# Final combine stage reworked into groups of four token tiles, with its constants loaded early and its buffers moved

A Trainium2 kernel in raw Bass, reviewed for correctness before it was run.

## The reference

~~~python
import jax, jax.numpy as jnp
from jax import lax
import numpy as np
D_MODEL = 1024
BATCH = 1
SEQ = 1024
DEPTH = 1
D_MIX = D_MODEL
D_SGU = D_MIX // 2
SGU_HEADS = 8
SGU_HEAD_DIM = D_SGU // SGU_HEADS
SGU_CHUNK = 128
D_GLA = D_MIX - D_SGU
GLA_HEADS = 4
GLA_DK = D_GLA // 2
GLA_HEAD_K = GLA_DK // GLA_HEADS
GLA_HEAD_V = D_GLA // GLA_HEADS
GLA_GATE_RANK = 16
GLA_TAU = 16.0
GLA_CHUNK = 64
D_IN = 2 * D_SGU + 2 * GLA_DK + 2 * D_GLA + GLA_GATE_RANK
N_EXPERTS = 32
TOP_K = 4
D_EXPERT = D_MODEL
SWIGLU_LIMIT = 7.0
SWIGLU_ALPHA = 1.702
MOE_BLOCK = 128
EPS = 1e-6
kernel_name = "hybrid_sgu_gla_moe_block"
def rms_norm(x, g):
    xf = x.astype(jnp.float32)
    y = xf * lax.rsqrt(jnp.mean(xf * xf, axis=-1, keepdims=True) + EPS)
    return (y * g.astype(jnp.float32)).astype(x.dtype)
def spatial_gating(u, v, g_v, w_s, b_s):
    B, S, _ = u.shape
    N = S // SGU_CHUNK
    vh = rms_norm(v.reshape(B, S, SGU_HEADS, SGU_HEAD_DIM), g_v.reshape(SGU_HEADS, SGU_HEAD_DIM))
    vc = vh.reshape(B, N, SGU_CHUNK, SGU_HEADS, SGU_HEAD_DIM)
    w_causal = jnp.tril(w_s)
    sv = jnp.einsum('hts,bnshd->bnthd', w_causal, vc) + b_s.T[None, None, :, :, None]
    return (u.reshape(B, N, SGU_CHUNK, SGU_HEADS, SGU_HEAD_DIM) * sv).reshape(B, S, D_SGU)
def gated_linear_attention(q, k, v, log_a):
    B, S, H, dk = q.shape
    dv = v.shape[-1]
    N = S // GLA_CHUNK
    dt = q.dtype
    def chunk(t):
        return t.reshape(B, N, GLA_CHUNK, H, t.shape[-1]).transpose(0, 3, 1, 2, 4)
    qc, kc, vc = chunk(q) * (GLA_HEAD_K ** -0.5), chunk(k), chunk(v)
    bcum = jnp.cumsum(chunk(log_a).astype(jnp.float32), axis=3)
    blast = bcum[:, :, :, -1:, :]
    q_s = qc * jnp.exp(bcum).astype(dt)
    k_s = kc * jnp.exp(-bcum).astype(dt)
    k_dec = kc * jnp.exp(blast - bcum).astype(dt)
    scores = jnp.einsum('bhnid,bhnjd->bhnij', q_s, k_s)
    causal = jnp.tril(jnp.ones((GLA_CHUNK, GLA_CHUNK), dtype=bool))
    scores = jnp.where(causal, scores, jnp.zeros((), dt))
    intra = jnp.einsum('bhnij,bhnjv->bhniv', scores, vc)
    d_state = jnp.einsum('bhncd,bhncv->bhndv', k_dec, vc)
    decay = jnp.exp(blast[:, :, :, 0, :]).astype(d_state.dtype)
    def step(state, inp):
        dn, dsn = inp
        return dn[..., None] * state + dsn, state
    init = jnp.zeros((B, H, dk, dv), d_state.dtype)
    _, prev = lax.scan(step, init, (jnp.moveaxis(decay, 2, 0), jnp.moveaxis(d_state, 2, 0)))
    prev = jnp.moveaxis(prev, 0, 2)
    inter = jnp.einsum('bhncd,bhndv->bhncv', q_s, prev)
    o = intra + inter
    return o.transpose(0, 2, 3, 1, 4).reshape(B, S, H, dv)
def moe_ffn(xn, w_router, b_router, w_gate, b_gate, w_up, b_up, w_down, b_down):
    B, S, D = xn.shape
    T = B * S
    xt = xn.reshape(T, D)
    logits = (xt @ w_router + b_router).astype(jnp.float32)
    top_v, top_i = lax.top_k(logits, TOP_K)
    probs = jax.nn.softmax(top_v, axis=-1).astype(xn.dtype)
    TK = T * TOP_K
    flat_e = top_i.reshape(TK)
    flat_tok = jnp.repeat(jnp.arange(T, dtype=jnp.int32), TOP_K)
    flat_w = probs.reshape(TK)
    order = jnp.argsort(flat_e, stable=True)
    sorted_e = flat_e[order]
    counts = jnp.bincount(flat_e, length=N_EXPERTS)
    start = jnp.cumsum(counts) - counts
    padded = ((counts + MOE_BLOCK - 1) // MOE_BLOCK) * MOE_BLOCK
    pend = jnp.cumsum(padded)
    pstart = pend - padded
    dest = pstart[sorted_e] + (jnp.arange(TK, dtype=jnp.int32) - start[sorted_e])
    n_blocks = -(-TK // MOE_BLOCK) + N_EXPERTS
    P = n_blocks * MOE_BLOCK
    tok_buf = jnp.zeros((P,), jnp.int32).at[dest].set(flat_tok[order])
    w_buf = jnp.zeros((P,), xn.dtype).at[dest].set(flat_w[order])
    block_e = jnp.clip(jnp.searchsorted(pend, jnp.arange(n_blocks) * MOE_BLOCK, side='right'), 0, N_EXPERTS - 1)
    x_blocks = xt[tok_buf].reshape(n_blocks, MOE_BLOCK, D)
    def expert_block(args):
        xb, e = args
        g = jnp.minimum(xb @ w_gate[e] + b_gate[e], SWIGLU_LIMIT)
        u = jnp.clip(xb @ w_up[e] + b_up[e], -SWIGLU_LIMIT, SWIGLU_LIMIT)
        hdn = (u + 1.0) * (g * jax.nn.sigmoid(SWIGLU_ALPHA * g))
        return hdn @ w_down[e] + b_down[e]
    out = lax.map(expert_block, (x_blocks, block_e)).reshape(P, D)
    y = jnp.zeros((T, D), out.dtype).at[tok_buf].add(out * w_buf[:, None])
    return y.reshape(B, S, D)
def setup_inputs(seed: int = 0) -> dict:
    key = jax.random.key(seed)
    ks = jax.random.split(key, 26)
    f32 = jnp.float32
    L = DEPTH
    def nrm(k, shape, scale):
        return jax.random.normal(k, shape, f32) * scale
    def gain(k, shape):
        return 1.0 + 0.05 * jax.random.normal(k, shape, f32)
    return {
        "x": jax.random.normal(ks[0], (BATCH, SEQ, D_MODEL), f32),
        "c": jax.random.normal(ks[1], (BATCH, D_MODEL), f32),
        "w_ada": nrm(ks[2], (L, D_MODEL, 6 * D_MODEL), 0.5 * D_MODEL ** -0.5),
        "b_ada": nrm(ks[3], (L, 6 * D_MODEL), 0.02),
        "g_pre_mix": gain(ks[4], (L, D_MODEL)),
        "w_in": nrm(ks[5], (L, D_MODEL, D_IN), D_MODEL ** -0.5),
        "g_sgu_v": gain(ks[6], (L, D_SGU)),
        "w_s": nrm(ks[7], (L, SGU_HEADS, SGU_CHUNK, SGU_CHUNK), SGU_CHUNK ** -0.5),
        "b_s": gain(ks[8], (L, SGU_HEADS, SGU_CHUNK)),
        "w_gk2": nrm(ks[9], (L, GLA_GATE_RANK, GLA_DK), GLA_GATE_RANK ** -0.5),
        "b_gk": nrm(ks[10], (L, GLA_DK), 0.1),
        "g_gla_out": gain(ks[11], (L, GLA_HEAD_V)),
        "w_out": nrm(ks[12], (L, D_MIX, D_MODEL), D_MIX ** -0.5),
        "g_post_mix": gain(ks[13], (L, D_MODEL)),
        "g_pre_ffn": gain(ks[14], (L, D_MODEL)),
        "w_router": nrm(ks[15], (L, D_MODEL, N_EXPERTS), D_MODEL ** -0.5),
        "b_router": nrm(ks[16], (L, N_EXPERTS), 0.01),
        "w_gate": nrm(ks[17], (L, N_EXPERTS, D_MODEL, D_EXPERT), D_MODEL ** -0.5),
        "b_gate": nrm(ks[18], (L, N_EXPERTS, D_EXPERT), 0.01),
        "w_up": nrm(ks[19], (L, N_EXPERTS, D_MODEL, D_EXPERT), D_MODEL ** -0.5),
        "b_up": nrm(ks[20], (L, N_EXPERTS, D_EXPERT), 0.01),
        "w_down": nrm(ks[21], (L, N_EXPERTS, D_EXPERT, D_MODEL), D_EXPERT ** -0.5),
        "b_down": nrm(ks[22], (L, N_EXPERTS, D_MODEL), 0.01),
        "g_post_ffn": gain(ks[23], (L, D_MODEL)),
    }
def reference(x, c, w_ada, b_ada, g_pre_mix, w_in, g_sgu_v, w_s, b_s, w_gk2, b_gk, g_gla_out, w_out,
              g_post_mix, g_pre_ffn, w_router, b_router, w_gate, b_gate, w_up, b_up, w_down, b_down, g_post_ffn):
    B, S, _ = x.shape
    split_at = list(np.cumsum([D_SGU, D_SGU, GLA_DK, GLA_DK, D_GLA, D_GLA]))
    h = x
    for l in range(DEPTH):
        mods = jax.nn.silu(c) @ w_ada[l] + b_ada[l]
        shift1, scale1, gate1, shift2, scale2, gate2 = [m[:, None, :] for m in jnp.split(mods, 6, axis=-1)]
        n = rms_norm(h, g_pre_mix[l]) * (1.0 + scale1) + shift1
        proj = n @ w_in[l]
        u_s, v_s, q, k, v, r, g_low = jnp.split(proj, split_at, axis=-1)
        a_out = spatial_gating(jax.nn.gelu(u_s), jax.nn.gelu(v_s), g_sgu_v[l], w_s[l], b_s[l])
        log_a = jax.nn.log_sigmoid((g_low @ w_gk2[l] + b_gk[l]).astype(jnp.float32)) / GLA_TAU
        o = gated_linear_attention(q.reshape(B, S, GLA_HEADS, GLA_HEAD_K),
                                   k.reshape(B, S, GLA_HEADS, GLA_HEAD_K),
                                   v.reshape(B, S, GLA_HEADS, GLA_HEAD_V),
                                   log_a.reshape(B, S, GLA_HEADS, GLA_HEAD_K))
        o = rms_norm(o, g_gla_out[l]).reshape(B, S, D_GLA) * jax.nn.silu(r)
        mix = jnp.concatenate([a_out, o], axis=-1) @ w_out[l]
        h = h + gate1 * rms_norm(mix, g_post_mix[l])
        n2 = rms_norm(h, g_pre_ffn[l]) * (1.0 + scale2) + shift2
        f = moe_ffn(n2, w_router[l], b_router[l], w_gate[l], b_gate[l], w_up[l], b_up[l], w_down[l], b_down[l])
        h = h + gate2 * rms_norm(f, g_post_ffn[l])
    return h
_drawn_inputs = setup_inputs
def setup_inputs(seed=0):
    import zlib
    import numpy as np
    out = dict(_drawn_inputs(seed))
    spreads = {}
    factors = {'g_sgu_v': 3.391,
     'b_s': 2.865,
     'b_gk': 2.676,
     'g_gla_out': 2.751,
     'b_router': 2.708,
     'b_gate': 8.0,
     'b_up': 8.0,
     'b_down': 8.0,
     'g_post_ffn': 4.039}
    for name, (base, spread) in spreads.items():
        noise = np.random.default_rng([zlib.crc32(name.encode()), seed]).standard_normal(out[name].shape)
        drawn = base * np.exp(spread * noise) if base else spread * noise
        out[name] = __import__('jax').numpy.asarray(drawn.astype(out[name].dtype))
    for name, factor in factors.items():
        out[name] = (out[name] * factor).astype(out[name].dtype)
    return out
~~~

## The kernel before

This version passed the check below.

Parts that the change does not touch are left out, as marked.

~~~python
from contextlib import ExitStack
import concourse.bass as bass
from concourse import mybir
F32 = mybir.dt.float32
I32 = mybir.dt.int32
U32 = mybir.dt.uint32
ALU = mybir.AluOpType
ACT = mybir.ActivationFunctionType
AX_X = mybir.AxisListType.X
P = 128
D = 1024
KD = D // P
T = 1024
NT = T // P
DS = 512
SH, SHD = 8, 64
GH, GV = 4, 128
DK = 64
CH = 64
RANK = 16
DIN = 2576
E = 32
TOPK = 4
BLK = 3
CAP = BLK * P
NCHUNK = -(-T // CAP)
COLS = NCHUNK * BLK
TPITCH = 512
NCOL = (E + 1) * COLS
EMPTY = 1 << 20
NOVER = (NCHUNK - 1) * E
WIDTHS = [w for w in range(64, 320, 32) if w < CAP] + [CAP]
LIMIT = 7.0
ALPHA = 1.702
EPS = 1e-6
SPARE = KD * DIN
class Chain:
    def __init__(self, eng, sem):
        self.eng, self.sem, self.n = eng, sem, 0
    def restart(self):
        self.eng.sem_clear(self.sem)
        self.n = 0
    def settle(self):
        self.n += 1
        self.eng.sem_inc(self.sem, 1)
        self.eng.wait_ge(self.sem, self.n)
    def link(self, ins):
        self.n += 1
        ins.then_inc(self.sem, 1)
        self.eng.wait_ge(self.sem, self.n)
def hybrid_block(nc, a, out):
    ctx = ExitStack()
    with ctx:
        def sb(name, shape, dt=F32):
            return ctx.enter_context(nc.sbuf_tensor(name, shape, dt))
        def sem(name):
            return ctx.enter_context(nc.semaphore(name))
        def dram(name, shape, dt=F32):
            return nc.dram_tensor(name, shape, dt, kind="Internal").ap()
# ... lines 60 to 62 left out
        slot_dram = dram("slot_dram", (P * TPITCH, 1), I32)
        gate2_dram = dram("gate2_dram", (1, D))
        W = sb("W", [P, 6 * 4096])
        WO = sb("WO", [P, 8192])
        BIG = sb("BIG", [P, 6144])
# ... lines 68 to 136 left out
        AB = sb("AB", [P, 4, KD])
# ... lines 138 to 140 left out
        vs = sb("vs", [P, 3, SH])
        os_ = sb("os_", [P, 3, GH])
        ms = sb("ms", [P, 8])
        iotaE = sb("iotaE", [P, E])
        iotaEi = sb("iotaEi", [P, E], I32)
# ... lines 146 to 152 left out
        ex4 = sb("ex4", [P, TOPK])
        exsum = sb("exsum", [P, 2])
        oneh = sb("oneh", [P, TOPK, E])
        tmpk = sb("tmpk", [P, TOPK, E])
        chosen = sb("chosen", [P, E])
        csum = sb("csum", [P, E])
        cum = sb("cum", [P, E])
        rank = sb("rank", [P, TOPK])
        ranki = sb("ranki", [P, TOPK], I32)
        ia = sb("ia", [P, TOPK], I32)
        ib = sb("ib", [P, TOPK], I32)
        ic = sb("ic", [P, TOPK], I32)
        iab = sb("iab", [P, TOPK], I32)
        slot = sb("slot", [P, TOPK], I32)
        sslot = sb("sslot", [P, TOPK], I32)
        probs = sb("probs", [P, NT, TOPK])
        wden = sb("wden", [P, NT, E])
        pcur = sb("pcur", [P, TOPK])
        wcur = sb("wcur", [P, E])
        wdT = sb("wdT", [E, P])
        bgT = sb("bgT", [P, E, KD])
        buT = sb("buT", [P, E, KD])
        bcur = sb("bcur", [P, 2, KD])
        sidx = sb("sidx", [P, NCOL], I32)
        scol = sb("scol", [P, BLK], I32)
        scur = sb("scur", [P, BLK], I32)
        gcur = sb("gcur", [P, BLK], I32)
        cnti = sb("cnti", [1, E + 1], I32)
        overn = sb("overn", [1, NOVER], I32)
        overo = sb("overo", [1, NOVER], I32)
        overf = osq[0:1, 0:3 * NOVER].rearrange("p (a n) -> p a n", a=3)
        overt = sb("overt", [1, 1], I32)
        ps = [ctx.enter_context(nc.psum_tensor(f"ps{i}", [P, 512], F32)) for i in range(8)]
        T0, T1, R0, R1, QK, ZB, SG, OB = ps
        TD = ps[4:8]
        c_in = sem("c_in")
        c2_in = sem("c2_in")
        x_loaded = sem("x_loaded")
# ... lines 191 to 256 left out
        n2T_ready = sem("n2T_ready")
        lg_done = sem("lg_done")
        dif_ready = sem("dif_ready")
        ex_ready = sem("ex_ready")
# ... lines 261 to 268 left out
        psum_init = sem("psum_init")
        xgt_done = sem("xgt_done")
        xTa = sem("xTa")
        xTd = sem("xTd")
        gup_done = sem("gup_done")
        gup_free = sem("gup_free")
        g_ready = sem("g_ready")
        sig_ready = sem("sig_ready")
        hid_ready = sem("hid_ready")
        down_done = sem("down_done")
        yo_ready = sem("yo_ready")
        yo_free = sem("yo_free")
        moe_done = sem("moe_done")
        bd_in = sem("bd_in")
        wcur_ready = sem("wcur_ready")
        wdt_done = sem("wdt_done")
        wdT_ready = sem("wdT_ready")
        bias_done = sem("bias_done")
        f_ready = sem("f_ready")
        fstat = sem("fstat")
        g2_in = sem("g2_in")
        g2_ready = sem("g2_ready")
        prefill_in = sem("prefill_in")
        ada_in = [sem(f"ada_in{i}") for i in range(2)]
        win_in = [sem(f"win_in{i}") for i in range(2)]
        scattered = [sem(f"scattered{k}") for k in range(TOPK)]
        piece_in = [sem(f"piece_in{s}") for s in range(6)]
        xg_in = [sem(f"xg_in{b}") for b in range(BLK)]
        y_stored = [sem(f"y_stored{b}") for b in range(BLK)]
        y_in = [sem(f"y_in{i}") for i in range(2)]
        hb_in = [sem(f"hb_in{i}") for i in range(2)]
        o_ready = [sem(f"o_ready{i}") for i in range(2)]
        out_stored = [sem(f"out_stored{i}") for i in range(2)]
        oslot_free = [sem(f"oslot_free{i}") for i in range(2)]
        const_in = sem("const_in")
        N_CONST = 16
        ADA = [(m, half) for m in (1, 0, 2, 3, 4, 5) for half in (0, 1)]
        EARLY = 4
        def x_rows(t):
            return a["x"][0, bass.ds(t * P, P), :]
        def xrow(t):
            return xh[:, bass.ds(t % 3, 1), :].rearrange("p a d -> p (a d)")
        def rowbuf(t, j):
            return rows[:, bass.ds(t % 2, 1), j, :].rearrange("p a n -> p (a n)")
        def stage4(i):
            lo = i * 6144
            return W[:, lo:lo + 4096], W[:, lo + 4096:lo + 5120], W[:, lo + 5120:lo + 6144]
        gate2 = W[:, 12288:13312]
        badarow = W[:, 13312:14336]
        gfrow = W[:, 14336:15360]
        junk4 = W[:, 15360:16384]
        bdown = W[0:E, 16384:17408]
        def bcast_row(src, n):
            return src.rearrange("(o n) -> o n", o=1).broadcast_to((P, n))
        def overflow(eng, body):
            over = eng.value_load(overt[0:1, 0:1], min_val=0, max_val=NOVER)
            with eng.If(over > 0):
                with eng.Fori(0, NOVER) as j:
                    left = eng.value_load(overn[0:1, bass.ds(j, 1)], min_val=-T, max_val=T)
                    nth = eng.value_load(overo[0:1, bass.ds(j, 1)], min_val=0, max_val=NOVER)
                    with eng.If(left > 0):
                        body(j % E, j // E + 1, nth, left)
        block = ctx.enter_context(nc.Block())
        @block.sync
        def _(sp):
            sp.dma_start(ccol[:], a["c"].rearrange("b (p k) -> p (b k)", k=KD)).then_inc(c_in, 16)
            sp.dma_start(xh[:, 0, :], x_rows(0)).then_inc(x_loaded, 16)
            for dst, src in (
                    (nT, a["w_s"][0].rearrange("h t s -> t h s")),
                    (xn[0:SH, 0:P], a["b_s"][0]),
                    (xn[0:2, P:2 * P], a["b_gk"][0].rearrange("(a p) -> a p", a=2)),
                    (cat[0:E, :], a["b_gate"][0]),
                    (xh[0:E, 1, :], a["b_up"][0]),
                    (badac[:, 0:2, :], a["b_ada"][0, 0:2 * D].rearrange("(m p k) -> p m k", m=2, k=KD)),
                    (badac[:, 2:4, :], a["b_ada"][0, 3 * D:5 * D].rearrange("(m p k) -> p m k", m=2, k=KD)),
                    (gpre[:, 0, :], a["g_pre_mix"][0].rearrange("(p k) -> p k", k=KD)),
                    (gpre[:, 1, :], a["g_pre_ffn"][0].rearrange("(p k) -> p k", k=KD)),
                    (wgk[:], a["w_gk2"][0]),
                    (wr[:], a["w_router"][0].rearrange("(p k) e -> p k e", k=KD)),
                    (gv_row[:], bcast_row(a["g_sgu_v"][0], DS)),
                    (go_row[:], bcast_row(a["g_gla_out"][0], GV)),
                    (br[:], bcast_row(a["b_router"][0], E)),
                    (gate1[:], bcast_row(a["b_ada"][0, 2 * D:3 * D], D)),
                    (gprow, bcast_row(a["g_post_mix"][0], D))):
                sp.dma_start(dst, src).then_inc(const_in, 16)
            w_in_v = a["w_in"][0].rearrange("(p k) n -> p k n", k=KD)
            for n, (m, half) in enumerate(ADA):
                if n == EARLY:
                    for j, (lo, hi) in enumerate(((0, D), (D, DIN))):
# ... lines 358 to 366 left out
            for t in (1, 2):
                sp.wait_ge(x_loaded, 16 * t)
                sp.dma_start(xh[:, t, :], x_rows(t)).then_inc(x_loaded, 16)
            for half, buf in ((0, osq), (1, vsq)):
                sp.wait_ge(ada_evac, len(ADA) - 1 + half)
                sp.dma_start(gate2_dram[:, half * 512:(half + 1) * 512], buf[0:1, :]).then_inc(gate2_stored, 16)
            ch = Chain(sp, sp_c)
            def store(t):
                ch.restart()
                sp.wait_ge(h_ready, t + 1)
                ch.settle()
                sp.dma_start(h_dram[bass.ds(t * P, P), :], xrow(t)).then_inc(h_stored, 16)
                sp.wait_ge(n2_ready, t + 1)
                sp.dma_start(n2_dram[bass.ds(t * P, P), :], hn[:]).then_inc(n2_stored, 16)
                sp.wait_ge(n2_stored, t * 16 + 16)
                sp.sem_inc(hn_free, 1)
            sp.sem_inc(hn_free, 1)
            with sp.Fori(0, NT - 3) as t:
                store(t)
                sp.wait_ge(h_stored, t * 16 + 16)
                ch.settle()
                sp.wait_ge(x_loaded, t * 16 + 48)
                ch.settle()
                sp.dma_start(xrow(t), x_rows(t + 3)).then_inc(x_loaded, 16)
            for t in range(NT - 3, NT - 1):
                store(t)
            def load_expert(e, n):
                gate, up, down = (a[w][0, bass.ds(e, 1), :, :] for w in ("w_gate", "w_up", "w_down"))
                for s in range(6):
                    if n is not None:
                        if s < 2:
                            sp.wait_ge(gup_done, n * KD - 4)
                        elif s < 4:
                            sp.wait_ge(gup_done, n * KD)
                        else:
                            sp.wait_ge(down_done, n * BLK)
                    elif s == 5:
                        store(NT - 1)
                        sp.wait_ge(cat_ready, NT)
                        sp.wait_ge(h_stored, 16 * NT)
                    if s < 4:
                        src = (gate if s % 2 == 0 else up).rearrange("e (p k) f -> p (e k) f", k=KD)[
                            :, :, (s // 2) * 512:(s // 2) * 512 + 512]
                        dst = pieces[s].rearrange("p (k f) -> p k f", k=KD)
                    else:
                        src = down.rearrange("e (k p) d -> p (e k) d", p=P)[:, (s - 4) * 4:(s - 4) * 4 + 4, :]
                        dst = pieces[s].rearrange("p (k f) -> p k f", k=4)
                    sp.dma_start(dst, src).then_inc(piece_in[s], 16)
            sp.wait_ge(glow_done, NT)
            load_expert(0, None)
            with sp.Fori(1, E) as e:
                load_expert(e, e)
            sp.wait_ge(cnt_ready, 1)
            overflow(sp, lambda e, c, nth, left: load_expert(e, nth + E))
            sp.wait_ge(moe_done, 1)
            for dst, src in ((gate2, bcast_row(gate2_dram[0], D)),
                             (badarow, bcast_row(a["b_ada"][0, 5 * D:6 * D], D)),
                             (gfrow, bcast_row(a["g_post_ffn"][0], D)),
                             (bdown, a["b_down"][0])):
                sp.dma_start(dst, src).then_inc(g2_in, 16)
            def load_y(t, i):
                yb, hb, _ = stage4(i)
                sp.dma_start(yb, y_dram.rearrange("(t k) d -> t (k d)", k=TOPK)[bass.ds(t * P, P), :]
                             ).then_inc(y_in[i], 16)
                sp.dma_start(hb, h_dram[bass.ds(t * P, P), :]).then_inc(hb_in[i], 16)
            def store_out(j, i):
                sp.wait_ge(o_ready[i], j + 1)
                sp.dma_start(out[0, bass.ds(j * (2 * P) + i * P, P), :], stage4(i)[2]).then_inc(out_stored[i], 16)
            for i in range(2):
                load_y(i, i)
                sp.sem_inc(oslot_free[i], 1)
            with sp.Fori(0, NT // 2 - 1) as j:
                for i in range(2):
                    store_out(j, i)
                    load_y(j * 2 + (i + 2), i)
                    sp.wait_ge(out_stored[i], j * 16 + 16)
                    sp.sem_inc(oslot_free[i], 1)
            for i in range(2):
                store_out(NT // 2 - 1, i)
            for i in range(2):
                sp.wait_ge(out_stored[i], 16 * (NT // 2))
        @block.gpsimd
        def _(pool):
            ch = Chain(pool, pool_c)
            link = ch.link
            g = nc.gpsimd
            link(g.memset(ident[:], 0.0))
            link(g.affine_select(out=ident[:], in_=ident[:], compare_op=ALU.not_equal, fill=1.0, base=0,
                                 pattern=[[-1, P]], channel_multiplier=1))
            link(g.memset(ones[:], 1.0))
            link(g.memset(before[:], 1.0))
            link(g.affine_select(out=before[:], in_=before[:], compare_op=ALU.is_ge, fill=0.0, base=-1,
                                 pattern=[[1, P]], channel_multiplier=-1))
            link(g.memset(keep, 1.0))
            link(g.affine_select(out=keep, in_=keep, compare_op=ALU.is_ge, fill=0.0, base=0,
                                 pattern=[[0, GH], [1, P]], channel_multiplier=-1))
            link(g.memset(keep[0:CH, :, CH:P], 0.0))
            link(g.memset(reset[:], 1.0))
            for c in range(4):
# ... lines 466 to 480 left out
            pool.wait_ge(prefill_in, 16)
            with pool.Fori(0, NT) as t:
                ch.restart()
                pool.wait_ge(slot_ready, t + 1)
                ch.settle()
# ... lines 486 to 541 left out
        def _(pe):
            mm, tr = nc.tensor.matmul, nc.tensor.transpose
            def four(bank, src, k0=0):
                for k in range(4):
                    last = tr(bank[:, k * P:(k + 1) * P], src(k0 + k), ident[:])
# ... lines 547 to 620 left out
            def tile(t, back, ahead):
# ... lines 622 to 674 left out
                pe.wait_ge(cat_ready, t + 1)
                four(T0, lambda k: cat[:, k * P:(k + 1) * P]).then_inc(catt_done, 1)
                four(T1, lambda k: cat[:, k * P:(k + 1) * P], 4).then_inc(catt_done, 1)
                if ahead:
# ... lines 679 to 693 left out
            def transpose_n2(t):
                pe.wait_ge(n2_ready, t + 1)
                four(T0, by_k(hn[:]))
                four(T1, by_k(hn[:]), 4).then_inc(n2t_done, 1)
            def logits(t):
                pe.wait_ge(n2T_ready, t * 2 + 2)
                for k in range(KD):
                    last = mm(ZB[:, 0:E], catT[:, k, :], wr[:, k, :], start=(k == 0), stop=(k == KD - 1))
                last.then_inc(lg_done, 1)
            def ranks(t):
                pe.wait_ge(chosen_ready, t + 1)
                mm(OB[:, 0:E], before[:], chosen[:], start=True, stop=False)
                mm(OB[:, 0:E], ones[:], csum[:], start=False, stop=True).then_inc(cum_done, 1)
            tile(0, False, 2)
            with pe.Fori(1, NT - 2) as t:
# ... lines 709 to 715 left out
            pe.wait_ge(slot_ready, NT)
            mm(OB[:, 0:E], ones[:], csum[:], start=True, stop=True).then_inc(cnt_done, 1)
            def transpose_rows(m, cnt):
                for b in range(BLK):
# ... lines 720 to 757 left out
            def down(m, cnt):
                for b in range(BLK):
# ... lines 760 to 766 left out
                    def full():
                        if b == 2:
                            pe.wait_ge(yo_ready, m * BLK + 2)
                        for t in range(KD):
# ... lines 771 to 773 left out
                            for j, bank in ((0, lo), (1, hi)):
                                last = mm(bank[:, :], hT[:, t, b * P:(b + 1) * P], w[:, t % 4, j * 512:(j + 1) * 512],
                                          start=(t == 0), stop=(t == KD - 1))
                        last.then_inc(down_done, 1)
                    if b == 0:
                        full()
                    else:
                        with pe.If(cnt > b * P):
                            full()
                        with pe.Else():
                            mm(ps[0][:, 0:64], ident[:], ident[:, 0:64], start=True, stop=True).then_inc(down_done, 1)
            def one_pass(m, cnt, following):
                pe.wait_ge(xTa, m * BLK + BLK)
                pe.wait_ge(xTd, m * BLK + BLK)
                gate_up_by_count(m, cnt)
                pe.wait_ge(yo_ready, m * BLK + 1)
                transpose_rows(m + 1, following)
                down(m, cnt)
            pe.wait_ge(cnt_ready, 1)
            pe.wait_ge(psum_init, 1)
            transpose_rows(0, pe.value_load(cnti[0:1, 0:1], min_val=0, max_val=T))
            with pe.Fori(0, E) as e:
                cnt = pe.value_load(cnti[0:1, bass.ds(e, 1)], min_val=0, max_val=T)
                following = pe.value_load(cnti[0:1, bass.ds(e + 1, 1)], min_val=0, max_val=T)
                one_pass(e, cnt, following)
            def again(e, c, nth, left):
                pe.wait_ge(yo_ready, nth * BLK + (E * BLK + 1))
                transpose_rows(nth + (E + 1), left)
                pe.wait_ge(xTa, nth * BLK + (E + 2) * BLK)
                pe.wait_ge(xTd, nth * BLK + (E + 2) * BLK)
                gate_up_by_count(nth + E, left)
                down(nth + E, left)
            overflow(pe, again)
            with pe.Fori(0, NT) as t:
                pe.wait_ge(wcur_ready, t + 1)
                tr(T0[0:E, 0:P], wcur[:], ident[:]).then_inc(wdt_done, 1)
                pe.wait_ge(wdT_ready, t + 1)
                for j, bank in ((0, R0), (1, R1)):
                    last = mm(bank[:, :], wdT[:], bdown[:, j * 512:(j + 1) * 512], start=True, stop=True)
                last.then_inc(bias_done, 1)
        @block.scalar
        def _(act):
            ch = Chain(act, act_c)
            link = ch.link
            A = nc.scalar.activation
            def root(dst, src, n, done):
                A(dst, src, ACT.Sqrt, bias=eps[:, 0:1], scale=1.0 / n).then_inc(done, 1)
            def x_stats(t):
                act.wait_ge(x_loaded, t * 16 + 16)
                act.wait_ge(xt_done, t)
                link(A(xn[:], xrow(t), ACT.Square, accum_out=xs[:, 0:1]))
                root(xs[:, 1:2], xs[:, 0:1], D, xstat)
            def gelu_uv(t, u, v):
                act.wait_ge(u_done, t + 1)
                A(rowbuf(t, 0), u[:, :], ACT.Gelu_apprx_tanh).then_inc(gu_ready, 1)
                act.wait_ge(v_done, t + 1)
                A(rowbuf(t, 1), v[:, :], ACT.Gelu_apprx_tanh).then_inc(gv_ready, 1)
            def v_root(t):
                act.wait_ge(vsum_ready, t + 1)
                root(vs[:, 1, :], vs[:, 0, :], SHD, vrstd_ready)
            def copy_value(t, bank):
                act.wait_ge(vv_done, t + 1)
# ... lines 836 to 839 left out
            def copy_glow(t):
                act.wait_ge(glow_done, t + 1)
                A(glT[:], ZB[0:RANK, 0:P], ACT.Copy).then_inc(gl_ready, 1)
            act.sem_inc(yo_ready, 1)
            act.wait_ge(const_ready, 1)
# ... lines 845 to 847 left out
            act.wait_ge(wst_evac, 2)
            link(A(xn[:], xrow(0), ACT.Square, accum_out=xs[:, 0:1]))
            root(xs[:, 1:2], xs[:, 0:1], D, xstat)
            gelu_uv(0, OB, T1)
# ... lines 852 to 857 left out
            def tile(t, back, ahead):
# ... lines 859 to 874 left out
                act.wait_ge(o_done, t + 1)
                A(osq[:], QK[:, :], ACT.Square).then_inc(osq_ready, 1)
                act.wait_ge(osum_ready, t + 1)
                root(os_[:, 1, :], os_[:, 0, :], GV, orstd_ready)
# ... lines 879 to 894 left out
            def exps(t):
                act.wait_ge(dif_ready, t + 1)
                A(ex4[:], dif4[:], ACT.Exp, accum_out=exsum[:, 0:1]).then_inc(ex_ready, 1)
            tile(0, False, 2)
            with act.Fori(1, NT - 2) as t:
                tile(t, True, 2)
            tile(NT - 2, True, 1)
            tile(NT - 1, True, 0)
            exps(NT - 1)
            def fills(m):
# ... lines 905 to 915 left out
                act.wait_ge(yo_free, m + 1)
                for b in range(BLK):
                    lo, hi = (TD[2], TD[3]) if b % 2 == 0 else (TD[0], TD[1])
                    act.wait_ge(down_done, m * BLK + (b + 1))
                    A(yo[:, b, 0:512], lo[:, :], ACT.Copy)
                    A(yo[:, b, 512:D], hi[:, :], ACT.Copy).then_inc(yo_ready, 1)
            act.wait_ge(cnt_ready, 1)
            act.wait_ge(psum_init, 1)
            fills(0)
            with act.Fori(0, E) as e:
                sigmoids(e)
                fills(e + 1)
                down_rows(e)
            def again(e, c, nth, left):
                fills(nth + (E + 1))
                sigmoids(nth + E)
                down_rows(nth + E)
            overflow(act, again)
            with act.Fori(0, NT) as t:
                ch.restart()
                act.wait_ge(f_ready, t + 1)
                fb = W[:, bass.ds((t % 2) * 6144, D)]
                link(A(junk4, fb, ACT.Square, accum_out=ms[:, 0:1]))
                root(ms[:, 1:2], ms[:, 0:1], D, fstat)
        @block.vector
        def _(dve):
            ch = Chain(dve, dve_c)
            link = ch.link
            v = nc.vector
            def b3(src, n):
                return src.unsqueeze(2).broadcast_to((P, src.shape[1], n))
            def inverse(dst):
                link(v.reciprocal(dst, dst))
            def normed_x(t):
                dve.wait_ge(xstat, t + 1)
                inverse(xs[:, 1:2])
                v.tensor_scalar(xn[:], xrow(t), xs[:, 1:2], None, ALU.mult).then_inc(xn_ready, 1)
            def modulate(dst, A_, B_, done):
                for k in range(KD):
                    bank = (T0, T1)[k // 4]
                    last = v.tensor_scalar(dst[:, k, :], bank[:, (k % 4) * P:(k % 4 + 1) * P], A_[:, k:k + 1], B_[:, k:k + 1],
                                           ALU.mult, ALU.add)
                    if k % 4 == 3:
                        last.then_inc(done, 1)
# ... lines 960 to 962 left out
            def v_squares(t):
                dve.wait_ge(gv_ready, t + 1)
                link(v.tensor_tensor(vsq, rowbuf(t, 1), rowbuf(t, 1), ALU.mult))
                v.tensor_reduce(vs[:, 0, :], vsq.rearrange("p (h d) -> p h d", h=SH), AX_X, ALU.add).then_inc(vsum_ready, 1)
            def v_norm(t):
                dve.wait_ge(vrstd_ready, t + 1)
                inverse(vs[:, 1, :])
                r = rowbuf(t, 1)
                r3 = r.rearrange("p (h d) -> p h d", h=SH)
                link(v.tensor_tensor(r3, r3, b3(vs[:, 1, :], SHD), ALU.mult))
                v.tensor_tensor(r, r, gv_row[:], ALU.mult).then_inc(vh_ready, 1)
            def decay_state(src, dst, bank, at):
                for h in range(GH):
                    lo, j = (h % 2) * DK, h // 2
# ... lines 977 to 990 left out
            v.tensor_scalar(buT[:], T1[:, 64:64 + KD * E].rearrange("p (k e) -> p e k", k=KD), 1.0, None,
                            ALU.add).then_inc(wst_evac, 1)
            for n in range(EARLY):
                dve.wait_ge(ada_done, n + 1)
                v.tensor_copy(adarow[0:1, n // 2, (n % 2) * 512:(n % 2 + 1) * 512], (R0, R1)[n % 2][0:1, :]).then_inc(ada_evac, 1)
            dve.wait_ge(adat_done, 1)
            def columns(j):
# ... lines 998 to 1006 left out
            for n in range(EARLY, len(ADA)):
# ... lines 1008 to 1015 left out
                dst = gate1[:, cols]
                v.tensor_tensor(dst, bank, dst, ALU.add).then_inc(ada_evac, 1)
                dve.wait_ge(ada_evac, n + 1)
                link(v.tensor_tensor(dst, dst, gprow[:, cols], ALU.mult))
# ... lines 1020 to 1025 left out
            def tile(t, back, ahead):
# ... lines 1027 to 1049 left out
                v.tensor_tensor(ks[:], k, enb[:], ALU.mult)
                v.tensor_tensor(kdT, k, dec[:], ALU.mult).then_inc(qks_ready, 1)
                if back:
                    n2_columns(t - 1)
# ... lines 1054 to 1074 left out
                dve.wait_ge(osq_ready, t + 1)
                v.tensor_reduce(os_[:, 0, :], osq[:].rearrange("p (h d) -> p h d", h=GH), AX_X, ALU.add).then_inc(osum_ready, 1)
                dve.wait_ge(st1_ready, t + 1)
                decay_state(1, 0, ZB, P - 1).then_inc(st0_ready, 1)
                dve.wait_ge(orstd_ready, t + 1)
                inverse(os_[:, 1, :])
                o3 = cat[:, DS:D].rearrange("p (h d) -> p h d", h=GH)
                link(v.tensor_tensor(o3, QK[:, :].rearrange("p (h d) -> p h d", h=GH), b3(os_[:, 1, :], GV), ALU.mult))
                link(v.tensor_tensor(o3, o3, go_row[:].unsqueeze(1).broadcast_to((P, GH, GV)), ALU.mult))
                v.tensor_tensor(cat[:, DS:D], cat[:, DS:D], rowbuf(t, 3), ALU.mult).then_inc(cat_ready, 1)
                if ahead:
                    v_norm(t + 1)
                dve.wait_ge(catt_done, t * 2 + 1)
                v.tensor_copy(catT[:, 0:4, :], T0[:, :].rearrange("p (k n) -> p k n", k=4)).then_inc(catTd, 1)
                if ahead == 2:
                    normed_x(t + 2)
                dve.wait_ge(mstat, t + 1)
                inverse(ms[:, 3:4])
                for j, bank in ((0, R0), (1, R1)):
                    link(v.scalar_tensor_tensor(out=cat[:, j * 512:(j + 1) * 512], in0=bank[:, :], scalar=ms[:, 3:4],
                                                in1=gate1[:, j * 512:(j + 1) * 512], op0=ALU.mult, op1=ALU.mult))
                v.tensor_tensor(xrow(t), xrow(t), cat[:], ALU.add).then_inc(h_ready, 1)
            def normed_h(t):
                dve.wait_ge(hstat, t + 1)
                inverse(ms[:, 5:6])
                dve.wait_ge(hn_free, t + 1)
                v.tensor_scalar(hn[:], xrow(t), ms[:, 5:6], None, ALU.mult).then_inc(n2_ready, 1)
            def n2_columns(t):
                dve.wait_ge(n2t_done, t + 1)
                modulate(catT, A2, B2, n2T_ready)
            def read_logits(t):
                dve.wait_ge(lg_done, t + 1)
                link(v.tensor_tensor(lg[:], ZB[:, 0:E], br[:], ALU.add))
            def choose(t):
# ... lines 1109 to 1111 left out
                link(v.tensor_tensor(oneh[:], iotaE[:].unsqueeze(1).broadcast_to((P, TOPK, E)), b3(tif[:], E), ALU.is_equal))
                v.tensor_reduce(chosen[:], oneh[:].rearrange("p k e -> p e k"), AX_X, ALU.add).then_inc(chosen_ready, 1)
                v.tensor_scalar(dif4[:], top8[:, 0:TOPK], top8[:, 0:1], None, ALU.subtract).then_inc(dif_ready, 1)
            def weigh(t):
# ... lines 1116 to 1123 left out
            def place(t):
# ... lines 1125 to 1135 left out
                link(v.tensor_copy(vcur[:], vals[:, bass.ds(t, 1), :].rearrange("p a k -> p (a k)")))
                v.tensor_tensor(slot[:], iab[:], ic[:], ALU.add).then_inc(slot_ready, 1)
                dve.wait_ge(slot_ready, t + 1)
            tile(0, False, 2)
# ... lines 1140 to 1174 left out
            def hidden(m, e):
                ch.restart()
                link(v.tensor_copy(bcur[:, 0, :], bgT[:, bass.ds(e, 1), :].rearrange("p a k -> p (a k)")))
                link(v.tensor_copy(bcur[:, 1, :], buT[:, bass.ds(e, 1), :].rearrange("p a k -> p (a k)")))
                def finish(f):
                    dve.wait_ge(sig_ready, m * KD + (f + 1))
                    link(v.tensor_tensor(g_sb[:, f % 2, :], g_sb[:, f % 2, :], s_sb[:, f % 2, :], ALU.mult))
                    v.scalar_tensor_tensor(out=hT[:, f, :], in0=u_sb[:, f % 2, :], scalar=1.0 - LIMIT, in1=g_sb[:, f % 2, :],
                                           op0=ALU.max, op1=ALU.mult).then_inc(hid_ready, 1)
                for f in range(KD):
                    if f >= 2:
                        dve.wait_ge(hid_ready, m * KD + (f - 1))
                    dve.wait_ge(gup_done, m * KD + (f + 1))
                    v.tensor_scalar(g_sb[:, f % 2, :], ps[f % 2][:, 0:CAP], bcur[:, 0, f:f + 1], LIMIT,
                                    ALU.add, ALU.min).then_inc(g_ready, 1)
                    v.tensor_scalar(u_sb[:, f % 2, :], ps[2 + f % 2][:, 0:CAP], bcur[:, 1, f:f + 1], LIMIT + 1.0,
                                    ALU.add, ALU.min).then_inc(gup_free, 1)
                    if f:
                        finish(f - 1)
                finish(KD - 1)
                dve.wait_ge(hid_ready, m * KD + KD)
                ch.settle()
            fills(0)
            with dve.Fori(0, E) as e:
                hidden(e, e)
                fills(e + 1)
            def again(e, c, nth, left):
                fills(nth + (E + 1))
                hidden(nth + E, e)
            overflow(dve, again)
            dve.wait_ge(g2_in, 64)
            ch.restart()
            link(v.tensor_tensor(gate2, gate2, badarow, ALU.add))
            link(v.tensor_tensor(gate2, gate2, gfrow, ALU.mult))
            with dve.Fori(0, NT // 2) as j:
                for i in range(2):
                    ch.restart()
                    t = j * 2 + i
                    yb, hb, ob = stage4(i)
                    link(v.tensor_copy(pcur[:], probs[:, bass.ds(t, 1), :].rearrange("p a k -> p (a k)")))
                    v.tensor_copy(wcur[:], wden[:, bass.ds(t, 1), :].rearrange("p a e -> p (a e)")).then_inc(wcur_ready, 1)
                    dve.wait_ge(wdt_done, t + 1)
                    v.tensor_copy(wdT[:], T0[0:E, 0:P]).then_inc(wdT_ready, 1)
                    dve.wait_ge(bias_done, t + 1)
                    dve.wait_ge(y_in[i], j * 16 + 16)
                    for c, bank in ((0, R0), (1, R1)):
                        last = v.scalar_tensor_tensor(out=yb[:, c * 512:(c + 1) * 512], in0=yb[:, c * 512:(c + 1) * 512],
                                                      scalar=pcur[:, 0:1], in1=bank[:, :], op0=ALU.mult, op1=ALU.add)
                    link(last)
                    for k in range(1, TOPK):
                        last = v.scalar_tensor_tensor(out=yb[:, 0:D], in0=yb[:, k * D:(k + 1) * D], scalar=pcur[:, k:k + 1],
                                                      in1=yb[:, 0:D], op0=ALU.mult, op1=ALU.add)
                        if k < TOPK - 1:
                            link(last)
                    last.then_inc(f_ready, 1)
                    dve.wait_ge(fstat, t + 1)
                    inverse(ms[:, 1:2])
                    dve.wait_ge(hb_in[i], j * 16 + 16)
                    link(v.scalar_tensor_tensor(out=yb[:, 0:D], in0=yb[:, 0:D], scalar=ms[:, 1:2], in1=gate2,
                                                op0=ALU.mult, op1=ALU.mult))
                    dve.wait_ge(oslot_free[i], j + 1)
                    v.tensor_tensor(ob, yb[:, 0:D], hb, ALU.add).then_inc(o_ready[i], 1)
def kernel(**inputs):
    import numpy as np
    import concourse.bacc as bacc
    from concourse.bass_utils import run_bass_kernel_spmd as run
    nc = bacc.Bacc("TRN2", target_bir_lowering=False, num_devices=1)
    arrays, aps = {}, {}
    for name in inputs:
        array = np.ascontiguousarray(inputs[name])
        arrays["in_" + name] = array
        aps[name] = nc.dram_tensor("in_" + name, array.shape, mybir.dt.from_np(array.dtype), kind="ExternalInput").ap()
    out = nc.dram_tensor("out_h", (1, T, D), F32, kind="ExternalOutput").ap()
    hybrid_block(nc, aps, out)
    return run(nc, [arrays], core_ids=[0]).results[0]["out_h"]
~~~

## The change

The last stage of the kernel sums each token's four expert rows, adds the weighted down-projection bias, normalises, gates and adds the residual. The change handles four token tiles per trip, using four slots that fill `W`, and overlaps one tile's weighted sum with the previous tile's normalisation. Bias matmuls alternate between two pairs of PSUM banks so that TensorE runs ahead of VectorE. The gate, bias and gain rows move into buffers that are idle during the expert phase, so their loads are issued right after the first expert's weights.

~~~diff
--- before.py
+++ after.py
@@ -29,8 +29,9 @@
 NCOL = (E + 1) * COLS
 EMPTY = 1 << 20
 NOVER = (NCHUNK - 1) * E
 WIDTHS = [w for w in range(64, 320, 32) if w < CAP] + [CAP]
+NS = 4
 LIMIT = 7.0
 ALPHA = 1.702
 EPS = 1e-6
 SPARE = KD * DIN
@@ -167,10 +168,9 @@
         sslot = sb("sslot", [P, TOPK], I32)
         probs = sb("probs", [P, NT, TOPK])
         wden = sb("wden", [P, NT, E])
         pcur = sb("pcur", [P, TOPK])
-        wcur = sb("wcur", [P, E])
-        wdT = sb("wdT", [E, P])
+        pcur4 = sb("pcur4", [P, NS * TOPK])
         bgT = sb("bgT", [P, E, KD])
         buT = sb("buT", [P, E, KD])
         bcur = sb("bcur", [P, 2, KD])
         sidx = sb("sidx", [P, NCOL], I32)
@@ -283,8 +283,9 @@
         wcur_ready = sem("wcur_ready")
         wdt_done = sem("wdt_done")
         wdT_ready = sem("wdT_ready")
         bias_done = sem("bias_done")
+        bias_read = sem("bias_read")
         f_ready = sem("f_ready")
         fstat = sem("fstat")
         g2_in = sem("g2_in")
         g2_ready = sem("g2_ready")
@@ -294,13 +295,13 @@
         scattered = [sem(f"scattered{k}") for k in range(TOPK)]
         piece_in = [sem(f"piece_in{s}") for s in range(6)]
         xg_in = [sem(f"xg_in{b}") for b in range(BLK)]
         y_stored = [sem(f"y_stored{b}") for b in range(BLK)]
-        y_in = [sem(f"y_in{i}") for i in range(2)]
-        hb_in = [sem(f"hb_in{i}") for i in range(2)]
-        o_ready = [sem(f"o_ready{i}") for i in range(2)]
-        out_stored = [sem(f"out_stored{i}") for i in range(2)]
-        oslot_free = [sem(f"oslot_free{i}") for i in range(2)]
+        y_in = [sem(f"y_in{i}") for i in range(NS)]
+        hb_in = [sem(f"hb_in{i}") for i in range(NS)]
+        o_ready = [sem(f"o_ready{i}") for i in range(NS)]
+        out_stored = [sem(f"out_stored{i}") for i in range(NS)]
+        oslot_free = [sem(f"oslot_free{i}") for i in range(NS)]
         const_in = sem("const_in")
         N_CONST = 16
         ADA = [(m, half) for m in (1, 0, 2, 3, 4, 5) for half in (0, 1)]
         EARLY = 4
@@ -312,13 +313,15 @@
             return rows[:, bass.ds(t % 2, 1), j, :].rearrange("p a n -> p (a n)")
         def stage4(i):
             lo = i * 6144
             return W[:, lo:lo + 4096], W[:, lo + 4096:lo + 5120], W[:, lo + 5120:lo + 6144]
-        gate2 = W[:, 12288:13312]
-        badarow = W[:, 13312:14336]
-        gfrow = W[:, 14336:15360]
-        junk4 = W[:, 15360:16384]
-        bdown = W[0:E, 16384:17408]
+        gate2 = gate1[:]
+        badarow, gfrow, junk4 = hn[:], xh[:, 0, :], xh[:, 2, :]
+        bdown = xh[0:E, 1, :]
+        wdT = WO[0:E, 6144:6144 + NS * P]
+        wcur = WO[:, 6144 + NS * P:6144 + NS * (P + E)]
+        def bias_banks(i):
+            return ((R0, R1), (QK, ZB))[i % 2]
         def bcast_row(src, n):
             return src.rearrange("(o n) -> o n", o=1).broadcast_to((P, n))
         def overflow(eng, body):
             over = eng.value_load(overt[0:1, 0:1], min_val=0, max_val=NOVER)
@@ -403,8 +406,9 @@
                     elif s == 5:
                         store(NT - 1)
                         sp.wait_ge(cat_ready, NT)
                         sp.wait_ge(h_stored, 16 * NT)
+                        sp.wait_ge(lg_done, NT)
                     if s < 4:
                         src = (gate if s % 2 == 0 else up).rearrange("e (p k) f -> p (e k) f", k=KD)[
                             :, :, (s // 2) * 512:(s // 2) * 512 + 512]
                         dst = pieces[s].rearrange("p (k f) -> p k f", k=KD)
@@ -413,39 +417,37 @@
                         dst = pieces[s].rearrange("p (k f) -> p k f", k=4)
                     sp.dma_start(dst, src).then_inc(piece_in[s], 16)
             sp.wait_ge(glow_done, NT)
             load_expert(0, None)
+            for dst, src in ((gate2, bcast_row(gate2_dram[0], D)),
+                             (badarow, bcast_row(a["b_ada"][0, 5 * D:6 * D], D)),
+                             (gfrow, bcast_row(a["g_post_ffn"][0], D)),
+                             (bdown, a["b_down"][0])):
+                sp.dma_start(dst, src).then_inc(g2_in, 16)
             with sp.Fori(1, E) as e:
                 load_expert(e, e)
             sp.wait_ge(cnt_ready, 1)
             overflow(sp, lambda e, c, nth, left: load_expert(e, nth + E))
             sp.wait_ge(moe_done, 1)
-            for dst, src in ((gate2, bcast_row(gate2_dram[0], D)),
-                             (badarow, bcast_row(a["b_ada"][0, 5 * D:6 * D], D)),
-                             (gfrow, bcast_row(a["g_post_ffn"][0], D)),
-                             (bdown, a["b_down"][0])):
-                sp.dma_start(dst, src).then_inc(g2_in, 16)
             def load_y(t, i):
                 yb, hb, _ = stage4(i)
                 sp.dma_start(yb, y_dram.rearrange("(t k) d -> t (k d)", k=TOPK)[bass.ds(t * P, P), :]
                              ).then_inc(y_in[i], 16)
                 sp.dma_start(hb, h_dram[bass.ds(t * P, P), :]).then_inc(hb_in[i], 16)
             def store_out(j, i):
                 sp.wait_ge(o_ready[i], j + 1)
-                sp.dma_start(out[0, bass.ds(j * (2 * P) + i * P, P), :], stage4(i)[2]).then_inc(out_stored[i], 16)
-            for i in range(2):
+                sp.dma_start(out[0, (j * NS + i) * P:(j * NS + i + 1) * P, :], stage4(i)[2]).then_inc(out_stored[i], 16)
+            for i in range(NS):
                 load_y(i, i)
                 sp.sem_inc(oslot_free[i], 1)
-            with sp.Fori(0, NT // 2 - 1) as j:
-                for i in range(2):
+            for j in range(NT // NS):
+                for i in range(NS):
                     store_out(j, i)
-                    load_y(j * 2 + (i + 2), i)
-                    sp.wait_ge(out_stored[i], j * 16 + 16)
+                    if j < NT // NS - 1:
+                        load_y((j + 1) * NS + i, i)
+                for i in range(NS):
+                    sp.wait_ge(out_stored[i], (j + 1) * 16)
                     sp.sem_inc(oslot_free[i], 1)
-            for i in range(2):
-                store_out(NT // 2 - 1, i)
-            for i in range(2):
-                sp.wait_ge(out_stored[i], 16 * (NT // 2))
         @block.gpsimd
         def _(pool):
             ch = Chain(pool, pool_c)
             link = ch.link
@@ -803,15 +805,21 @@
                 pe.wait_ge(xTd, nth * BLK + (E + 2) * BLK)
                 gate_up_by_count(nth + E, left)
                 down(nth + E, left)
             overflow(pe, again)
-            with pe.Fori(0, NT) as t:
-                pe.wait_ge(wcur_ready, t + 1)
-                tr(T0[0:E, 0:P], wcur[:], ident[:]).then_inc(wdt_done, 1)
-                pe.wait_ge(wdT_ready, t + 1)
-                for j, bank in ((0, R0), (1, R1)):
-                    last = mm(bank[:, :], wdT[:], bdown[:, j * 512:(j + 1) * 512], start=True, stop=True)
-                last.then_inc(bias_done, 1)
+            pe.wait_ge(g2_in, 64)
+            with pe.Fori(0, NT // NS) as j:
+                pe.wait_ge(wcur_ready, j + 1)
+                for i in range(NS):
+                    last = tr(T0[0:E, i * P:(i + 1) * P], wcur[:, i * E:(i + 1) * E], ident[:])
+                last.then_inc(wdt_done, 1)
+                pe.wait_ge(wdT_ready, j + 1)
+                for i in range(NS):
+                    if i >= 2:
+                        pe.wait_ge(bias_read, j * NS + (i - 1))
+                    for c, bank in enumerate(bias_banks(i)):
+                        last = mm(bank[:, :], wdT[:, i * P:(i + 1) * P], bdown[:, c * 512:(c + 1) * 512], start=True, stop=True)
+                    last.then_inc(bias_done, 1)
         @block.scalar
         def _(act):
             ch = Chain(act, act_c)
             link = ch.link
@@ -930,14 +938,15 @@
                 fills(nth + (E + 1))
                 sigmoids(nth + E)
                 down_rows(nth + E)
             overflow(act, again)
-            with act.Fori(0, NT) as t:
+            act.wait_ge(g2_in, 64)
+            with act.Fori(0, NT // NS) as j:
                 ch.restart()
-                act.wait_ge(f_ready, t + 1)
-                fb = W[:, bass.ds((t % 2) * 6144, D)]
-                link(A(junk4, fb, ACT.Square, accum_out=ms[:, 0:1]))
-                root(ms[:, 1:2], ms[:, 0:1], D, fstat)
+                for i in range(NS):
+                    act.wait_ge(f_ready, j * NS + (i + 1))
+                    link(A(junk4, stage4(i)[0][:, 0:D], ACT.Square, accum_out=os_[:, 0, i:i + 1]))
+                    root(os_[:, 1, i:i + 1], os_[:, 0, i:i + 1], D, fstat)
         @block.vector
         def _(dve):
             ch = Chain(dve, dve_c)
             link = ch.link
@@ -1205,36 +1214,44 @@
             dve.wait_ge(g2_in, 64)
             ch.restart()
             link(v.tensor_tensor(gate2, gate2, badarow, ALU.add))
             link(v.tensor_tensor(gate2, gate2, gfrow, ALU.mult))
-            with dve.Fori(0, NT // 2) as j:
-                for i in range(2):
-                    ch.restart()
-                    t = j * 2 + i
-                    yb, hb, ob = stage4(i)
-                    link(v.tensor_copy(pcur[:], probs[:, bass.ds(t, 1), :].rearrange("p a k -> p (a k)")))
-                    v.tensor_copy(wcur[:], wden[:, bass.ds(t, 1), :].rearrange("p a e -> p (a e)")).then_inc(wcur_ready, 1)
-                    dve.wait_ge(wdt_done, t + 1)
-                    v.tensor_copy(wdT[:], T0[0:E, 0:P]).then_inc(wdT_ready, 1)
-                    dve.wait_ge(bias_done, t + 1)
-                    dve.wait_ge(y_in[i], j * 16 + 16)
-                    for c, bank in ((0, R0), (1, R1)):
-                        last = v.scalar_tensor_tensor(out=yb[:, c * 512:(c + 1) * 512], in0=yb[:, c * 512:(c + 1) * 512],
-                                                      scalar=pcur[:, 0:1], in1=bank[:, :], op0=ALU.mult, op1=ALU.add)
-                    link(last)
-                    for k in range(1, TOPK):
-                        last = v.scalar_tensor_tensor(out=yb[:, 0:D], in0=yb[:, k * D:(k + 1) * D], scalar=pcur[:, k:k + 1],
-                                                      in1=yb[:, 0:D], op0=ALU.mult, op1=ALU.add)
-                        if k < TOPK - 1:
-                            link(last)
-                    last.then_inc(f_ready, 1)
-                    dve.wait_ge(fstat, t + 1)
-                    inverse(ms[:, 1:2])
-                    dve.wait_ge(hb_in[i], j * 16 + 16)
-                    link(v.scalar_tensor_tensor(out=yb[:, 0:D], in0=yb[:, 0:D], scalar=ms[:, 1:2], in1=gate2,
-                                                op0=ALU.mult, op1=ALU.mult))
-                    dve.wait_ge(oslot_free[i], j + 1)
-                    v.tensor_tensor(ob, yb[:, 0:D], hb, ALU.add).then_inc(o_ready[i], 1)
+            def weighted_sum(j, i):
+                yb = stage4(i)[0]
+                dve.wait_ge(bias_done, j * NS + (i + 1))
+                dve.wait_ge(y_in[i], j * 16 + 16)
+                w = pcur4[:, i * TOPK:(i + 1) * TOPK]
+                for c, bank in enumerate(bias_banks(i)):
+                    last = v.scalar_tensor_tensor(out=yb[:, c * 512:(c + 1) * 512], in0=yb[:, c * 512:(c + 1) * 512],
+                                                  scalar=w[:, 0:1], in1=bank[:, :], op0=ALU.mult, op1=ALU.add)
+                last.then_inc(bias_read, 1)
+                dve.wait_ge(bias_read, j * NS + (i + 1))
+                for k in range(1, TOPK):
+                    last = v.scalar_tensor_tensor(out=yb[:, 0:D], in0=yb[:, k * D:(k + 1) * D], scalar=w[:, k:k + 1],
+                                                  in1=yb[:, 0:D], op0=ALU.mult, op1=ALU.add)
+                    if k < TOPK - 1:
+                        link(last)
+                last.then_inc(f_ready, 1)
+            def finish(j, i):
+                yb, hb, ob = stage4(i)
+                dve.wait_ge(fstat, j * NS + (i + 1))
+                inverse(os_[:, 1, i:i + 1])
+                dve.wait_ge(hb_in[i], j * 16 + 16)
+                link(v.scalar_tensor_tensor(out=yb[:, 0:D], in0=yb[:, 0:D], scalar=os_[:, 1, i:i + 1], in1=gate2,
+                                            op0=ALU.mult, op1=ALU.mult))
+                dve.wait_ge(oslot_free[i], j + 1)
+                v.tensor_tensor(ob, yb[:, 0:D], hb, ALU.add).then_inc(o_ready[i], 1)
+            with dve.Fori(0, NT // NS) as j:
+                ch.restart()
+                link(v.tensor_copy(pcur4[:], probs[:, bass.ds(j * NS, NS), :].rearrange("p a k -> p (a k)")))
+                v.tensor_copy(wcur, wden[:, bass.ds(j * NS, NS), :].rearrange("p a e -> p (a e)")).then_inc(wcur_ready, 1)
+                dve.wait_ge(wdt_done, j + 1)
+                v.tensor_copy(wdT, T0[0:E, :]).then_inc(wdT_ready, 1)
+                for i in range(NS):
+                    weighted_sum(j, i)
+                    if i:
+                        finish(j, i - 1)
+                finish(j, NS - 1)
 def kernel(**inputs):
     import numpy as np
     import concourse.bacc as bacc
     from concourse.bass_utils import run_bass_kernel_spmd as run
~~~

## The check

The check is the build for the chip, then a run in the instruction-level simulator with its race detector on. The run must end, and the outputs must be finite and agree with the reference within bounds. The ways it can end:

A. it passes
B. a data race: two accesses to the same memory (SBUF, PSUM or DRAM) that nothing orders, a PSUM bank conflict among them
C. a semaphore race: a wait that different increments can meet, or an increment or clear that is not ordered with a wait and can change what the wait sees
D. deadlock or hang: instructions wait on each other for ever, whether the build finds the cycle, the simulator stops, or the run times out
E. NaN or inf turns up in an output or on the way
F. wrong values: finite, but they differ from the reference by more than the check allows
G. a read of memory that was never written or still holds another tile's data, or an access out of bounds
H. the build refuses the kernel: no space, an operand or instruction that the hardware rules do not allow, or a check of the builder such as low-precision accumulation
I. the chip stops the program with an error

## The review, before the run

**Least trusted: reuse of `QK`/`ZB` by the bias matmuls.** `bias_banks(1)` is `(QK, ZB)`, that is `ps[4]` and `ps[5]`, which are also `TD[0]` and `TD[1]`. In the expert phase block b=1 of `down` accumulates there, and ScalarE evacuates it in `down_rows` with `A(yo[:, b, 0:512], lo[:, :], ACT.Copy)` and its partner.

The old tail used only `T0`, `R0` and `R1`. It also started only after `g2_in`, whose DMAs SP issued after `sp.wait_ge(moe_done, 1)`. Those DMAs now follow `load_expert(0, None)`, so `g2_in >= 64` says nothing about the end of the expert phase.

Waits TensorE passes before writing `QK` at j=0, i=1:
- `g2_in` 64: early DMAs only.
- `wcur_ready` 1: VectorE raises it after `hidden(E-1)` and `fills(E)`. These depend on ScalarE only as far as work that precedes `down_rows(E-1)`.
- `wdT_ready` 1: adds only TensorE's own transposes and a VectorE copy.
- `bias_read`: guarded by `if i >= 2`, so i=1 skips it.

In the last pass, m=31, `yo_ready` is 95 after b=0, 96 after b=1 and 97 after b=2. TensorE's last waits are `yo_ready >= m * BLK + 1` = 94 and, only if block 2 is full, `m * BLK + 2` = 95. It never waits for 96. Earlier passes were safe because the next pass waits for `m * BLK + 1`; the final pass has no successor.

The path from that copy through `moe_done`, `y_in[0]`, `weighted_sum(0, 0)` and `bias_read` 1 reaches TensorE only at i=2. The ScalarE reads and the i=1 matmul writes are therefore unordered. A count of 128 or less does not help, because `down_rows` reads both banks anyway. The left-out head of `down` likely only prepares the banks, and does not wait for their later evacuation. The simulated times may not overlap, since transposes, a copy and two matmuls come first, but no semaphore enforces it. The Trainium skill's PSUM page calls for guarding two engines by bank and quadrant.

**Other banks.** `T0`, `R0` and `R1` were last read by VectorE before `hid_ready`, which TensorE needs for `down`. Within the tail, i=2 and i=3 wait for `bias_read` 4j+1 and 4j+2. The next trip's i=0 follows `wcur_ready` 2, which comes after all four bank reads. Safe.

**Early constant loads.** `hn` was last read by the n2 transposes, covered by the new `sp.wait_ge(lg_done, NT)`, and by the n2 store, covered by `n2_stored`. `xh` is covered by `h_stored` 128 and `n2_ready` 8; `gate1` by `h_ready` 8. ScalarE and TensorE both wait for `g2_in` 64 before using `junk4` and `bdown`. No cycle: `lg_done` 8 does not need piece 5.

**`wcur`/`wdT` in `WO`.** Columns 6656:6784 and 6144:6656 are disjoint and below 8192. Rewrites at j=1 follow `bias_done` 4 and `wdt_done` 1. The expert-phase use of `WO` is not shown, a small residual risk.

**Counts.** Two trips give `bias_done`, `bias_read`, `f_ready` and `fstat` 8 each, and `wcur_ready`, `wdt_done` and `wdT_ready` 2 each, matching the waits. `oslot_free[i]` is 1, then 2 after `out_stored[i]` reaches 16; VectorE needs j+1. Final stores are awaited at 32. The chains restart with nothing pending.

**Slots.** 4 × 6144 = 24576 fills `W` exactly. `load_y` overwrites `yb` and `hb` only after `o_ready[i]`, while the store reads the disjoint `ob`. First loads follow `moe_done`.

**Shapes and numerics.** `pcur4` is 16 columns, `wcur` 128, and `wdT` 32 by 512, one full bank from four transposes. `os_` has GH = 4 columns for NS = 4. The arithmetic is unchanged. The change adds 11 semaphores and slightly reduces SBUF use.

A 11%, B 79%, C 2%, D 2%, E 1%, F 2%, G 1%, H 2%, I 0%.
Forecast: B.

## The result

The version failed with a data race.

~~~text
PsumBankConflict: PSUM bank conflict (core 0): PE WRITE(ps4) and the earlier Activation READ(ps4) both use PSUM bank 4, partitions 0-31, and nothing orders them: the earlier instruction is Activation instruction #1034 and engine PE is only synchronized with Activation instructions through #1031. Two engines may not access one 2048-byte PSUM bank within the same 32-partition quadrant at the same time, reads included and whether or not their bytes overlap (here partitions 0-127 on Activation and 0-127 on PE): the bank is one single-ported RAM per partition and the hardware does not arbitrate. On trn2 the NEFF runs to completion and NRT reports TRAINIUM_NC_ERROR_TYPE_PSUM_COLLISION (NRT_EXEC_COMPLETED_WITH_ERR, code 1004), a colliding read can return corrupted data and a colliding Activation or DVE write is mostly dropped; measured for every pairing of a PE write, an Activation read or write and a DVE read or write in one block, clean across quadrants and across banks. Order the two with a semaphore wait, or put them on different banks. (neuron-cc's scheduler fences such pairs, in a pass concourse does not run; Tile serializes the accesses to each PSUM bank.)
Prior Instruction I-5525 : ACT Activation wait:S[down_done]>=R[Activation_tmp_5522] out=[dt.float32@BIG_set+1024:[[6144, 128], [1, 512]]] in=[dt.float32@ps4_set:[[512, 128], [1, 512]], 0, 1, 0] func=ActivationFunctionType.Copy 
Current Instruction I-5157 :  PE Matmult out=[dt.float32@ps4_set:[[512, 128], [1, 512]]] in=[dt.float32@xh_set+1024:[[3072, 32], [1, 512]], dt.float32@WO_set+6272:[[8192, 32], [1, 128]]] start_tensor_calc=True stop_tensor_calc=True tile_size=(32, 128) tile_position=(0, 0) 
~~~

## The repair

A later version passed the same check. Against the failing version:

~~~diff
--- before.py
+++ after.py
@@ -314,19 +314,19 @@
         def stage4(i):
             lo = i * 6144
             return W[:, lo:lo + 4096], W[:, lo + 4096:lo + 5120], W[:, lo + 5120:lo + 6144]
         gate2 = gate1[:]
         badarow, gfrow, junk4 = hn[:], xh[:, 0, :], xh[:, 2, :]
         bdown = xh[0:E, 1, :]
         wdT = WO[0:E, 6144:6144 + NS * P]
         wcur = WO[:, 6144 + NS * P:6144 + NS * (P + E)]
         def bias_banks(i):
-            return ((R0, R1), (QK, ZB))[i % 2]
+            return ((R0, R1), (T0, T1))[i % 2]
         def bcast_row(src, n):
             return src.rearrange("(o n) -> o n", o=1).broadcast_to((P, n))
         def overflow(eng, body):
             over = eng.value_load(overt[0:1, 0:1], min_val=0, max_val=NOVER)
             with eng.If(over > 0):
                 with eng.Fori(0, NOVER) as j:
                     left = eng.value_load(overn[0:1, bass.ds(j, 1)], min_val=-T, max_val=T)
                     nth = eng.value_load(overo[0:1, bass.ds(j, 1)], min_val=0, max_val=NOVER)
                     with eng.If(left > 0):
~~~

## Why

**The two accesses.** The message names a PE write and an earlier Activation read, both of `ps4`.

- The PE matmul reads `xh_set+1024`, which is the first half of `bdown = xh[0:E, 1, :]`. It also reads `WO_set+6272`, and 6272 = 6144 + 128, so this is `wdT` with i=1.
- Its output is therefore the first bank of `bias_banks(1)`, which is `QK`, the same tensor as `ps[4]`.
- The Activation copy waits on `down_done` and reads `ps4`, which is also `TD[0]`. In `down_rows` only an odd b uses `TD[0]`, so this is b=1, the copy `A(yo[:, b, 0:512], lo[:, :], ACT.Copy)`.

**Why nothing orders them.** TensorE's `down` for b=1 raises `down_done`, and ScalarE then reads `ps4` and `ps5`. The read is announced by `yo_ready`.

Counting from the initial `act.sem_inc(yo_ready, 1)`, pass m=31 brings `yo_ready` to 95, 96 and 97. In that pass TensorE waits for 94 (`m * BLK + 1`) and, only when block 2 runs `full()` (a count above 256), for 95. The wait that covers an earlier pass's copies stands in the next pass. If no overflow pass runs, nothing after m=31 waits for 96. If one runs, `again` waits for 97 or more, and the same gap opens after the last overflow pass.

The waits in the tail before the i=1 matmul do not close the gap:

- `pe.wait_ge(g2_in, 64)` now covers DMAs issued right after `load_expert(0, None)`.
- `wcur_ready` and `wdT_ready` come from VectorE, whose work up to those increments does not depend on that final copy.
- `bias_read` is skipped by `if i >= 2`.

This agrees with the tool: PE is synchronised with Activation through #1031, and the read is #1034.

**What the change did.** Two parts meet here. The tail began to use `QK` and `ZB`, and the `g2_in` loads moved ahead of `sp.wait_ge(moe_done, 1)`. In the old tail TensorE's `wcur_ready` followed VectorE's `g2_in` wait, hence `moe_done`, and it used only `T0`, `R0` and `R1`. Keeping the loads late with `QK`/`ZB` would probably also have been ordered, but the code that raises `moe_done` is left out (not run).

**The repair.** One line changes: odd tiles now use `(T0, T1)`. This is a cure, because the tail no longer writes banks 4 and 5 at all. The new banks are ordered as follows:

- In `hidden`, `ps[0]` and `ps[1]` are read by VectorE, and `wcur_ready` comes after those reads.
- `T0` also holds the four `wcur` transposes. TensorE overwrites it at i=1 only after `pe.wait_ge(wdT_ready, j + 1)`, which the copy out of `T0` raises.
- At i=3 the wait `bias_read >= j * NS + 2` covers the reads of tile 1.
- The transposes of the next trip wait for `wcur_ready` 2, which VectorE raises after it has waited for `bias_read` 4.

The early loads stay as they were and the repaired version passed, so the check found no fault in them by themselves.

A TensorE wait on `moe_done` before the tail would probably be another remedy (not run; the code that raises it is left out). The message does not show whether the two accesses coincided in time, only that nothing orders them.

## On a chip

It can do harm: the Trainium skill's PSUM page reports, as measured on trn2, that a TensorE write and a ScalarE read on one bank and quadrant at the same time end with status 1004, and that colliding reads mostly return wrong data. By the code, a matmul that came wholly before the copy would also put bias sums in place of expert rows in `yo`, if block 1 of that pass holds tokens. Whether the two would really meet in time on a chip is not shown.

## The review in hindsight

The review named the fault and chose the right letter. The deciding step was to see that `QK` and `ZB` are `TD[0]` and `TD[1]`, and then to list each wait TensorE passes before the i=1 matmul with the `yo_ready` value it implies: 94, or 95 when block 2 runs `full()`, against the 96 that the b=1 copies raise. It also saw that the moved `g2_in` loads no longer stand for the end of the expert phase, and that `if i >= 2` exempts the tile concerned. The operand offsets in the message confirm i=1 and the odd block.

One small gap: it counted m=31 as the final pass and did not follow the overflow branch. There `again` waits for `yo_ready` 97 or more, so the unordered read moves to the last overflow pass. The conclusion is the same.

## What to carry to other kernels

When a later stage takes over PSUM banks under another name, resolve every alias to its bank number and find the last read and the last write of each bank on every engine. In a loop whose buffers are released by a wait in the next pass, the final pass has no such wait, so check what else orders the stage after the loop behind that pass before it reuses those buffers; other banks need the same check. When a load is moved earlier, list what its semaphore used to imply for its waiters, since that ordering goes with it.
